# A change to a kernel

A Trainium2 kernel in raw Bass. Each change is traced through the code before it is run; then its result is given, and at the end why.

## The inputs

From the reference program:

~~~python
D_MODEL = 1024
BATCH = 1
SEQ = 1024
DEPTH = 1
BLOCK = 128
HEAD_DIM = 64
A_HEADS = 4
A_QK = 32
A_V = 2 * A_QK
B_QHEADS = 4
B_KVHEADS = 2
B_WINDOW = 128
C_PATTERNS = ((128, 1), (512, 4), (2048, 16))
C_HEADS = 4
D_HEADS = 4
D_TOPK_MAX = 256
IDX_HEADS = 8
IDX_DIM = 32
REL_BUCKETS = 32
REL_MAX_DIST = 2048
A_BIAS0 = 0
B_BIAS0 = A_BIAS0 + A_HEADS
C_BIAS0 = B_BIAS0 + B_QHEADS
D_BIAS0 = C_BIAS0 + len(C_PATTERNS) * C_HEADS
N_BIAS_HEADS = D_BIAS0 + D_HEADS
N_BRANCH = 4
BRANCH_WIDTH = 256
N_EXPERTS = 16
N_GROUPS = 4
EXPERTS_PER_GROUP = N_EXPERTS // N_GROUPS
TOP_K = 2
GROUP_SCORE_TOPK = 2
D_FF_EXPERT = 256
MOE_BLOCK = 128
DEEPNORM_ALPHA = (2 * DEPTH) ** 0.25
DEEPNORM_BETA = (8 * DEPTH) ** -0.25
IN_WIDTH = sum(w for _, w in IN_SPLITS)
kernel_name = 'hybrid_gated_four_mixer_deepnorm_moe'
_drawn_inputs = setup_inputs
def setup_inputs(seed: int = 0) -> dict:
    key = jax.random.key(seed)
    ks = jax.random.split(key, 21)
    L, D, E, F = DEPTH, D_MODEL, N_EXPERTS, D_FF_EXPERT
    def nrm(k, shape, s):
        return jax.random.normal(k, shape, jnp.float32) * s
    return {
        'x': nrm(ks[0], (BATCH, SEQ, D), 1.0),
        'c': nrm(ks[1], (BATCH, D), 1.0),
        'rel_table': nrm(ks[2], (REL_BUCKETS, N_BIAS_HEADS), 0.5),
        'w_router': nrm(ks[3], (D, E), D ** -0.5),
        'b_router': nrm(ks[4], (E,), 0.01),
        'w_ada': nrm(ks[5], (L, D, 6 * D), 0.1 * D ** -0.5),
        'b_ada': nrm(ks[6], (L, 6 * D), 0.01),
        'w_in': nrm(ks[7], (L, D, IN_WIDTH), D ** -0.5),
        'a_lambda_q': nrm(ks[8], (L, 2, A_QK), 0.1),
        'a_lambda_k': nrm(ks[9], (L, 2, A_QK), 0.1),
        'a_subln_g': 1.0 + nrm(ks[10], (L, A_V), 0.01),
        'b_sinks': nrm(ks[11], (L, B_QHEADS), 0.5),
        'w_branch': nrm(ks[12], (L, N_BRANCH, BRANCH_WIDTH, D), BRANCH_WIDTH ** -0.5),
        'w_out': nrm(ks[13], (L, D, D), DEEPNORM_BETA * D ** -0.5),
        'ln1_g': 1.0 + nrm(ks[14], (L, D), 0.01),
        'ln1_b': nrm(ks[15], (L, D), 0.01),
        'w_exp_gate': nrm(ks[16], (L, E, D, F), D ** -0.5),
        'w_exp_up': nrm(ks[17], (L, E, D, F), D ** -0.5),
        'w_exp_down': nrm(ks[18], (L, E, F, D), DEEPNORM_BETA * F ** -0.5),
        'ln2_g': 1.0 + nrm(ks[19], (L, D), 0.01),
        'ln2_b': nrm(ks[20], (L, D), 0.01),
    }
def setup_inputs(seed=0):
    import zlib
    import numpy as np
    out = dict(_drawn_inputs(seed))
    spreads = {}
    factors = {'a_subln_g': 7.229, 'b_sinks': 23.08, 'ln2_g': 32.247, 'ln2_b': 33.487}
    for name, (base, spread) in spreads.items():
        noise = np.random.default_rng([zlib.crc32(name.encode()), seed]).standard_normal(out[name].shape)
        drawn = base * np.exp(spread * noise) if base else spread * noise
        out[name] = __import__('jax').numpy.asarray(drawn.astype(out[name].dtype))
    for name, factor in factors.items():
        out[name] = (out[name] * factor).astype(out[name].dtype)
    return out
~~~

## The kernel

This version passes the check below. Parts that the changes do not touch are left out, as marked.

~~~python
import math
from contextlib import ExitStack
import numpy as np
import concourse.bass as bass
from concourse import mybir
F32 = mybir.dt.float32
ALU = mybir.AluOpType
ACT = mybir.ActivationFunctionType
AX = mybir.AxisListType
P = 128
D = 1024
S = 1024
KT = D // P
NT = S // P
HALF = 512
HD = 64
NE = 16
FF = 256
ALPHA = 2.0 ** 0.25
EPS = 1e-5
LAM0 = 0.8 - 0.6 * math.exp(0.0)
TOPK = 256
MASKED = -1.0e30
TAKEN = -3.0e38
LOWEST = -3.4e38
SPLITS = (("a_q", 256), ("a_k", 256), ("a_v", 256), ("b_q", 256), ("b_k", 128), ("b_v", 128),
          ("c_q", 768), ("c_k", 768), ("c_v", 768), ("d_q", 256), ("d_k", 64), ("d_v", 64),
          ("i_q", 256), ("i_k", 32), ("i_w", 8), ("gate", 4096))
COL = {}
for _n, _w in SPLITS:
    COL[_n] = sum(w for _, w in SPLITS[:len(COL)])
IN_WIDTH = sum(w for _, w in SPLITS)
TABLES = (("A", 0, 1024, 1023, 1, 1023), ("B", 4, 256, 255, 1, 127), ("C0", 8, 256, 255, 1, 128),
# ... lines 34 to 38 left out
TAB_W = _o
def table_constants():
    onehot = np.zeros((32, TAB_W), np.float32)
    mask = np.zeros((4, TAB_W), np.float32)
# ... lines 43 to 51 left out
    sel = np.zeros((4, 2, P), np.float32)
    for h in range(4):
        sel[h, h // 2, (h % 2) * 64:(h % 2) * 64 + 64] = 1.0
    blockones = np.zeros((P, P), np.float32)
    blockones[:64, :64] = blockones[64:, 64:] = 1.0 / 64
    tri = np.where(np.arange(P)[None, :] <= np.arange(P)[:, None], 0.0, MASKED).astype(np.float32)
    iota = np.broadcast_to(np.arange(16, dtype=np.float32) - 99.0, (P, 16)).copy()
    return dict(onehot=onehot, tabmask=mask, headsel=sel.reshape(4, 256), blockones=blockones,
                ident=np.eye(P, dtype=np.float32), causal=tri, iota=iota)
N_TAB = sum(-(-(x[2] + P) // HALF) for x in TABLES)
def build(nc, t, out, scratch):
    ctx = ExitStack()
    with ctx:
        def sb(name, shape, dt=F32):
            return ctx.enter_context(nc.sbuf_tensor(name, shape, dt))
        def sem(name):
            return ctx.enter_context(nc.semaphore(name))
        KB = 256
        uT_ = sb("uT", [P, KT, S])
        oT_ = sb("oT", [P, 4, 2, S])
        ring_ = sb("ring", [P, 2, KT * HALF])
        qkv_ = sb("qkv", [P, 32 * KB])
        strips_ = sb("strips", [P, 30 * KB])
        SR = sb("SR", [P, 4, S])
        PT = sb("PT", [P, 2, S])
        isel = sb("isel", [P, 4224])
        ident = sb("ident_sb", [P, P])
# ... lines 79 to 83 left out
        modT = sb("modT", [P, 48])
# ... lines 85 to 97 left out
        stats = sb("stats", [P, 2, 2, 6])
        mv = sb("mv", [P, 2, 2])
        sd = sb("sd", [P, 2])
        uT, oT = uT_, oT_
        ring = [ring_[:, i, :].rearrange("p (k n) -> p k n", k=KT) for i in range(2)]
        qT = qkv_[:, 0:2 * S].rearrange("p (a s) -> p a s", a=2)
        kT = qkv_[:, 2 * S:4 * S].rearrange("p (a s) -> p a s", a=2)
        V = qkv_[:, 4 * S:6 * S].rearrange("p (t n) -> p t n", t=NT)
# ... lines 106 to 109 left out
        yacc = xn
        x1 = oT_[:, :, :, :].rearrange("p a b s -> p (a b) s")
        vT = uT_
# ... lines 113 to 117 left out
        rows = strips_[:, 0:6 * S].rearrange("p (r s) -> p r s", r=6)
        pb = [ctx.enter_context(nc.psum_tensor(f"pb{i}", [P, HALF], F32)) for i in range(2)]
        psS = [ctx.enter_context(nc.psum_tensor(f"psS{i}", [P, S], F32)) for i in range(2)]
        psT = ctx.enter_context(nc.psum_tensor("psT", [P, S], F32))
        HSLOT = SR[:, 0:2, :].rearrange("p a (f s) -> p a f s", f=2)
        SIG = SR[:, 2:4, :].rearrange("p a (b s) -> p (a b) s", b=2)
        route = strips_[:, 6 * S:6 * S + 11 * P].rearrange("p (r t e) -> p r t e", r=11, t=NT)
        small = strips_[:, 6 * S + 11 * P:6 * S + 12 * P]
        pair = [(psT[:, 0:HALF], psT[:, HALF:S]), (pb[0][:], pb[1][:])]
# ... lines 127 to 160 left out
        y_ready, y_taken, x1_ready = sem("y_ready"), sem("y_taken"), sem("x1_ready")
        var_ready, sd_ready = sem("var_ready"), sem("sd_ready")
        logit_ready, logit_max, logit_exp, route_ready = (sem(n) for n in ("logit_ready", "logit_max", "logit_exp", "route_ready"))
        e_in, e_used = [sem("e_in0"), sem("e_in1")], sem("e_used")
        gu_ready, gu_taken, gsig_ready = sem("gu_ready"), sem("gu_taken"), sem("gsig_ready")
        h_ready, h_used = sem("h_ready"), sem("h_used")
        down_ready, down_taken = sem("down_ready"), sem("down_taken")
        fin_ready, out_done = sem("fin_ready"), sem("out_done")
        phase = sem("phase")
        dve_step, act_step = sem("dve_step"), sem("act_step")
        w = t["w_in"][0]
# ... lines 172 to 174 left out
        PROJ = {}
        def branch_chunks(name, q, k, v):
            PROJ[name] = len(chunks)
            chunks.append([(w, q, 256, 0)] + k)
            chunks.append([v])
# ... lines 180 to 187 left out
        ORDER = ("B", "C0", "C1", "C2", "A", "D")
        VCOLS = {"A": 256, "B": 128, "C0": 256, "C1": 256, "C2": 256, "D": 64}
        KCOLS = {"A": 2, "B": 2, "C0": 2, "C1": 2, "C2": 2, "D": 1}
        BASE = {"B": 0, "C0": 32, "C1": 64, "C2": 96, "A": 128, "D": 192}
        N_IDX = 8 * (NT - 2)
# ... lines 193 to 203 left out
        def pt_banks(k0, k1):
            return -(-(k1 - k0) // 4)
# ... lines 206 to 211 left out
        def bias_strip(name, h, n):
            if name in "AD":
                return stripAD[:, h, S - n:S]
            if name == "B":
                return stripB[:, h, 256 - n:256]
            g = int(name[1])
            return stripC[g][:, h, 256 - n:256] if g < 2 else stripC[g][:, h, 0:P]
        def idx_tile(j):
            at = sum((i + 1) * P for i in range(2, j))
            return isel[:, at:at + (j + 1) * P]
        def tile_tokens(ap, name, j):
            if name == "C1":
                return ap.rearrange("p (a r) -> p r a", r=4)[:, j // 2, (j % 2) * P:(j % 2) * P + P]
            if name == "C2":
                return ap.rearrange("p (a r) -> p r a", r=8)[:, j, :]
            return ap[:, j * P:(j + 1) * P]
        def half_in_order(dst, src, name, hf):
            if name in ("C1", "C2"):
                r = 4 if name == "C1" else 8
                n = HALF // r
                return (dst.rearrange("p (r a) -> p r a", r=r)[:, :, hf * n:(hf + 1) * n],
                        src.rearrange("p (a r) -> p r a", r=r))
            return dst[:, hf * HALF:(hf + 1) * HALF], src
        def rows_to_tokens(dst, src, name, hf):
            if name in ("C1", "C2"):
                r = 4 if name == "C1" else 8
                return (dst.rearrange("p (a r) -> p r a", r=r)[:, hf * r // 2:(hf + 1) * r // 2, :],
                        src.rearrange("p (r a) -> p r a", r=r // 2))
            return dst[:, hf * HALF:(hf + 1) * HALF], src
        RAW = {"A": 0, "B": 1, "C0": 2, "C1": 0, "C2": 3, "D": 3}
        def stand(eng, n):
            eng.drain().then_inc(phase, 1)
            eng.wait_ge(phase, 5 * n)
        onehot = SR[0:32, :, :].rearrange("p r s -> p (r s)")[:, 0:TAB_W]
        relt = PT[0:32, 0, 0:24]
        bcols = SR[:, 0:2, :].rearrange("p r (c n) -> p (r c n)", n=64)
        fac = [SR[0:4, g, :] for g in range(3)]
        fmax = SR[0:4, 3, :]
        fden = [PT[0:4, 0, :], PT[0:4, 1, :], bm[0:4, 0, :]]
        N_CONST = 15
        def down_w(e):
            return isel[:, (e % 2) * 2 * S:(e % 2 + 1) * 2 * S].rearrange("p (k n) -> p k n", k=2)
        OUTS = {"A": 16 + 6 + NT + 5 * (8 + NT + 32)}
        block = ctx.enter_context(nc.Block())
        @block.sync
        def _(sp):
            for a, b in ((ident[:], t["ident"]), (causal[:], t["causal"]), (bones[:], t["blockones"]),
# ... lines 259 to 267 left out
                         (sink[:], t["b_sinks"][0:1, :].broadcast_to([P, 4]))):
                sp.dma_start(a, b, allow_slow_non_contiguous=True).then_inc(const_in, 16)
            def chunk(n):
                if n >= 2:
                    sp.wait_ge(w_used, n - 1)
                for src, c0, wd, at in chunks[n]:
                    sp.dma_start(ring[n % 2][:, :, at:at + wd],
                                 src[:, c0:c0 + wd].rearrange("(k p) n -> p k n", p=P)).then_inc(w_landed[n % 2], 16)
            chunk(0)
            chunk(1)
# ... lines 278 to 286 left out
            def strip(dst, name, h, s):
                width = {x[0]: x[2] for x in TABLES}[name]
                c0 = TAB_OFF[name] + P - 1
                src = scratch["shifted"][h, 0:P * (TAB_W + P)].rearrange("(p n) -> p n", p=P)[:, c0:c0 + width]
                sp.dma_start(dst, src).then_inc(s, 16)
# ... lines 292 to 296 left out
            for n in range(2, PROJ["D"]):
                chunk(n)
                if n == 13:
                    sp.wait_ge(mod_ready, 1)
                    for r, c0 in ((0, 16), (1, 40)):
                        sp.dma_start(scratch["gates"][r].rearrange("(k p) -> p k", p=P), modT[:, c0:c0 + 8],
                                     allow_slow_non_contiguous=True).then_inc(gcols_out, 16)
            sp.wait_ge(a_biased, 1)
            for h in range(4):
# ... lines 306 to 310 left out
            for r, src in enumerate((scratch["gates"][0:1, :], t["ln1_g"], t["ln1_b"],
                                     scratch["gates"][1:2, :], t["ln2_g"], t["ln2_b"])):
                sp.dma_start(rows[:, r, :], src.broadcast_to([P, D])).then_inc(rows_in, 16)
            for d in range(KT):
                if d >= 2:
# ... lines 316 to 321 left out
                                 t["w_branch"][0, b, :, d * P:(d + 1) * P].rearrange("(k p) n -> p k n", p=P)
                                 ).then_inc(wb_in[d % 2], 16)
            stand(sp, 2)
            for hf in range(2):
                sp.dma_start(ring[hf], t["w_out"][0][:, hf * HALF:(hf + 1) * HALF]
                             .rearrange("(k p) n -> p k n", p=P)).then_inc(wo_in, 16)
            for j in range(NT):
                if j >= 2:
                    sp.wait_ge(x1_ready, j - 1)
                sp.dma_start(SR[:, j % 2, :], t["x"][0, j * P:(j + 1) * P, :]).then_inc(xr_in[j % 2], 16)
            stand(sp, 3)
            sp.dma_start(PT[:, 0, 0:P].rearrange("p (k e) -> p k e", k=KT),
                         t["w_router"].rearrange("(k p) e -> p k e", p=P)).then_inc(router_in, 16)
            sp.dma_start(PT[:, 0, P:P + NE], t["b_router"].rearrange("(a n) -> a n", a=1).broadcast_to([P, NE])
                         ).then_inc(router_in, 16)
            for e in range(NE):
                if e >= 2:
                    sp.wait_ge(e_used, e - 1)
                for at, name in ((0, "w_exp_gate"), (FF, "w_exp_up")):
                    sp.dma_start(ring[e % 2][:, :, at:at + FF],
                                 t[name][0, e].rearrange("(k p) n -> p k n", p=P)).then_inc(e_in[e % 2], 16)
                sp.dma_start(down_w(e), t["w_exp_down"][0, e].rearrange("(k p) n -> p k n", p=P)
                             ).then_inc(e_in[e % 2], 16)
            for j in range(NT):
                sp.wait_ge(fin_ready, j + 1)
                sp.dma_start(out[0, j * P:(j + 1) * P, :], yacc[:, j, :]).then_inc(out_done, 16)
            sp.wait_ge(out_done, 16 * NT)
        @block.tensor
        def _(pe):
            mm = nc.tensor.matmul
# ... lines 352 to 357 left out
            def landed(n):
                pe.wait_ge(w_landed[n % 2], 16 * sum(len(chunks[i]) for i in range(n % 2, n + 1, 2)))
            def bank():
                if n_out >= 2:
                    pe.wait_ge(out_taken, n_out - 1)
                return pb[n_out % 2]
            def norm_bank():
                if n_norm >= 2:
                    pe.wait_ge(norm_taken, n_norm - 1)
                return psT[:, (n_norm % 2) * HALF:(n_norm % 2 + 1) * HALF]
# ... lines 368 to 583 left out
                    last = mm(psT[:, j * NE:(j + 1) * NE], vT[:, k, j * P:(j + 1) * P],
                              PT[:, 0, k * NE:(k + 1) * NE], start=(k == 0), stop=(k == KT - 1))
            last.then_inc(logit_ready, 1)
            n = m = 0
            for e in range(NE):
                pe.wait_ge(e_in[e % 2], 48 * (e // 2 + 1))
                for hf in range(2):
                    for f in range(2):
                        if n >= 2:
                            pe.wait_ge(gu_taken, n - 1)
                        for g in range(2):
                            for k in range(KT):
                                last = mm(psS[n % 2][:, g * HALF:(g + 1) * HALF],
                                          ring[e % 2][:, k, g * FF + f * P:g * FF + (f + 1) * P],
                                          vT[:, k, hf * HALF:(hf + 1) * HALF], start=(k == 0), stop=(k == KT - 1))
                        last.then_inc(gu_ready, 1)
                        n += 1
                if e == 0:
                    pe.wait_ge(route_ready, 1)
                for hf in range(2):
                    pe.wait_ge(h_ready, 4 * e + 2 * hf + 2)
                    for j in range(4 * hf, 4 * hf + 4):
                        if m >= 2:
                            pe.wait_ge(down_taken, m - 1)
                        for c in range(2):
                            for f in range(2):
                                last = mm(pair[m % 2][c], HSLOT[:, hf, f, (j % 4) * P:(j % 4 + 1) * P],
                                          down_w(e)[:, f, c * HALF:(c + 1) * HALF], start=(f == 0), stop=(f == 1))
                        last.then_inc(down_ready, 1)
                        m += 1
                    pe.drain().then_inc(h_used, 1)
                pe.drain().then_inc(e_used, 1)
        @block.scalar
        def _(act):
            fn = nc.scalar.activation
            n_out = n_self = n_pt = n_vT = 0
            def take(dst, src, scale=1.0, bias=None):
                nonlocal n_out
                act.wait_ge(out_ready, n_out + 1)
                if bias is None:
                    ins = fn(dst, src, ACT.Copy, scale=scale)
                else:
                    ins = fn(dst, src, ACT.Identity, scale=scale, bias=bias)
                ins.then_inc(out_taken, 1)
                n_out += 1
            def nxt():
                return pb[n_out % 2]
            act.wait_ge(const_in, 16 * N_CONST)
            fn(cT[:, 1, :], cT[:, 0, :], ACT.Exp, scale=-1.0).then_inc(act_step, 1)
            act.wait_ge(lam_sum, 1)
            fn(lam[:, 0:2], psT[:, HALF:HALF + 2], ACT.Exp).then_inc(lam_exp, 1)
            act.wait_ge(mod_ready, 1)
            for k in range(KT):
                for hf in range(2):
# ... lines 638 to 682 left out
                def take_output(i):
                    h, j, k0, k1 = todo[i]
                    dst = tile_tokens(oT[:, RAW[name], h // 2, :], name, j)
                    take(dst[(h % 2) * 64:(h % 2) * 64 + 64], nxt()[0:64, 0:P])
# ... lines 687 to 712 left out
            def take_vT(j):
                nonlocal n_out
                for hf in range(2):
                    act.wait_ge(out_ready, n_out + 1)
                    for q in range(4):
                        k = 4 * hf + q
                        ins = fn(vT[:, k, j * P:(j + 1) * P], pb[n_out % 2][:, q * P:(q + 1) * P], ACT.Identity,
                                 scale=modT[:, 32 + k:33 + k], bias=modT[:, 24 + k:25 + k])
                    ins.then_inc(out_taken, 1)
                    n_out += 1
            for j in range(NT):
                act.wait_ge(var_ready, j + 1)
                fn(sd[:, 0:1], mv[:, 0, 1:2], ACT.Sqrt, bias=epsc[:]).then_inc(sd_ready, 1)
                if j >= 2:
                    take_vT(j - 2)
            take_vT(NT - 2)
            take_vT(NT - 1)
            stand(act, 3)
            act.wait_ge(logit_max, 1)
            fn(route[:, 0], route[:, 0], ACT.Exp).then_inc(logit_exp, 1)
            for n in range(4 * NE):
                act.wait_ge(gu_ready, n + 1)
                if n >= 2:
                    act.wait_ge(gu_taken, n - 1)
                fn(SIG[:, n % 2, :], psS[n % 2][:, 0:HALF], ACT.Sigmoid).then_inc(gsig_ready, 1)
            for j in range(NT):
                act.wait_ge(var_ready, NT + j + 1)
                fn(sd[:, 0:1], mv[:, 0, 1:2], ACT.Sqrt, bias=epsc[:]).then_inc(sd_ready, 1)
        @block.gpsimd
        def _(pool):
            pool.wait_ge(stripAD_in, 128)
            n = 0
            for j in range(2, NT):
                pool.wait_ge(sel_ready, j - 1)
                for h in range(4):
                    if n >= 2:
                        pool.wait_ge(biased, BASE["D"] + 8 + n - 1)
                    elif n == 0:
                        pool.wait_ge(norm_taken, 4 + 24 + 4)
                        pool.wait_ge(sum_done, 2)
                    wd = (j + 1) * P
                    nc.gpsimd.tensor_tensor(bm[:, n % 2, 0:wd], stripAD[:, h, S - wd:S], idx_tile(j), ALU.add
                                            ).then_inc(bm_ready, 1)
                    n += 1
            stand(pool, 1)
            stand(pool, 2)
            stand(pool, 3)
        @block.vector
        def _(dve):
            v = nc.vector
            n_self = 0
            def step(ins):
                nonlocal n_self
                n_self += 1
                ins.then_inc(dve_step, 1)
                dve.wait_ge(dve_step, n_self)
            v.memset(epsc[:], EPS)
            dve.wait_ge(const_in, 16 * N_CONST)
            v.memset(PT[0:32, 1, 0:P], 1.0)
            v.tensor_tensor(PT[0:32, 1, P:P + 2], lamq[:, 0, :], lamq[:, 1, :], ALU.mult).then_inc(lam_ops, 1)
            dve.wait_ge(act_step, 1)
            step(v.tensor_scalar(cT[:, 1, :], cT[:, 1, :], 1.0, None, ALU.add))
# ... lines 775 to 809 left out
            def top_k(j):
                acc = idx_tile(j)
                for _ in range(TOPK // 8):
                    step(v.max(top8[:], acc))
                    step(v.match_replace(acc, top8[:], acc, TAKEN))
                v.tensor_scalar(acc, acc, TAKEN, MASKED, ALU.not_equal, ALU.mult).then_inc(sel_ready, 1)
            n_norm = n_diff = 0
            def norm_src():
                nonlocal n_norm
                dve.wait_ge(norm_ready, n_norm + 1)
                n_norm += 1
                return psT[:, ((n_norm - 1) % 2) * HALF:((n_norm - 1) % 2 + 1) * HALF]
            TOPS = {"B": (2, 3), "C0": (4,), "C1": (5,), "C2": (6,), "A": (7,), "D": ()}
# ... lines 823 to 939 left out
            def layer_norm(dst, tmp, r, n):
                for hf in range(2):
                    ins = v.bn_stats(stats[:, 0, hf, :], tmp[:, hf * HALF:(hf + 1) * HALF])
                    step(ins)
                step(v.bn_aggr(mv[:, 0, :], stats[:, 0, :, :].rearrange("p a b -> p (a b)")))
                dve.sem_inc(var_ready, 1)
                dve.wait_ge(sd_ready, n + 1)
                step(v.reciprocal(sd[:, 1:2], sd[:, 0:1]))
                step(v.tensor_scalar(dst, tmp, mv[:, 0, 0:1], sd[:, 1:2], ALU.subtract, ALU.mult))
                step(v.tensor_tensor(dst, dst, rows[:, r, :], ALU.mult))
                return v.tensor_tensor(dst, dst, rows[:, r + 1, :], ALU.add)
# ... lines 951 to 963 left out
            R = [route[:, i] for i in range(11)]
# ... lines 965 to 977 left out
            for a in range(4):
                for b in range(a + 1, 4):
# ... lines 980 to 982 left out
                    first = False
            def first_best(mask, vals, n, tmp_):
                iot = iota[:, 0:n].unsqueeze(1).broadcast_to([P, NT, n])
                spread = c1.unsqueeze(2).broadcast_to([P, NT, n])
                step(v.tensor_reduce(c1, vals, AX.X, ALU.max))
                step(v.tensor_tensor(tmp_, vals, spread, ALU.is_equal))
                step(v.tensor_tensor(tmp_, tmp_, iot, ALU.mult))
                step(v.tensor_reduce(c1, tmp_, AX.X, ALU.min))
                step(v.tensor_tensor(mask, iot, spread, ALU.is_equal))
# ... lines 992 to 997 left out
            step(v.tensor_scalar(R[7], R[6], 2.0 * MASKED, None, ALU.mult))
            step(v.tensor_tensor(R[5], R[5], R[7], ALU.add))
            first_best(R[8], R[5], NE, R[4])
            step(v.tensor_tensor(R[6], R[6], R[8], ALU.add))
            step(v.tensor_tensor(R[6], R[6], R[0], ALU.mult))
            step(v.tensor_reduce(c1, R[6], AX.X, ALU.add))
            step(v.reciprocal(c1, c1))
            v.tensor_tensor(R[9], R[6], b3(c1), ALU.mult).then_inc(route_ready, 1)
            dve.wait_ge(route_ready, 1)
            m = 0
            def hidden(n):
                e, hf, f = n // 4, n // 2 % 2, n % 2
                dve.wait_ge(gsig_ready, n + 1)
                dve.wait_ge(gu_ready, n + 1)
                if e >= 1:
                    dve.wait_ge(h_used, 2 * (e - 1) + hf + 1)
                step(v.tensor_tensor(SIG[:, n % 2, :], psS[n % 2][:, 0:HALF], SIG[:, n % 2, :], ALU.mult))
                v.tensor_tensor(HSLOT[:, hf, f, :], psS[n % 2][:, HALF:S], SIG[:, n % 2, :], ALU.mult).then_inc(gu_taken, 1)
                dve.wait_ge(gu_taken, n + 1)
                dve.sem_inc(h_ready, 1)
            for e in range(NE):
                for n in range(4 * e, 4 * e + 4):
                    hidden(n)
                for j in range(NT):
                    dve.wait_ge(down_ready, m + 1)
                    for c in range(2):
                        y = yacc[:, j, c * HALF:(c + 1) * HALF]
                        if e == 0:
                            ins = v.tensor_scalar(y, pair[m % 2][c], R[9][:, j, e:e + 1], None, ALU.mult)
                        else:
                            ins = v.scalar_tensor_tensor(y, pair[m % 2][c], R[9][:, j, e:e + 1], y, ALU.mult, ALU.add)
                    ins.then_inc(down_taken, 1)
                    m += 1
            dve.wait_ge(down_taken, m)
            for j in range(NT):
                step(v.tensor_tensor(yacc[:, j, :], yacc[:, j, :], rows[:, 3, :], ALU.mult))
                step(v.scalar_tensor_tensor(tmp, x1[:, j, :], ALPHA, yacc[:, j, :], ALU.mult, ALU.add))
                layer_norm(yacc[:, j, :], tmp, 4, NT + j).then_inc(fin_ready, 1)
_INS = ['x', 'c', 'rel_table', 'w_router', 'b_router', 'w_ada', 'b_ada', 'w_in', 'a_lambda_q', 'a_lambda_k',
        'a_subln_g', 'b_sinks', 'w_branch', 'w_out', 'ln1_g', 'ln1_b', 'w_exp_gate', 'w_exp_up', 'w_exp_down',
        'ln2_g', 'ln2_b']
def kernel(**inputs):
# ... lines 1040 to 1044 left out
    t = {name: nc.dram_tensor(f"in_{name}", a.shape, mybir.dt.from_np(a.dtype), kind="ExternalInput").ap()
         for name, a in arrays.items()}
    out = nc.dram_tensor("out", (1, S, D), F32, kind="ExternalOutput").ap()
    scratch = {"gtab": nc.dram_tensor("gtab", (4, TAB_W), F32, kind="Internal").ap(),
               "shifted": nc.dram_tensor("shifted", (4, P * (TAB_W + P + 1)), F32, kind="Internal").ap(),
               "gates": nc.dram_tensor("gate_rows", (2, D), F32, kind="Internal").ap()}
    build(nc, t, out, scratch)
    r = run_bass_kernel_spmd(nc, [{f"in_{n}": a for n, a in arrays.items()}], core_ids=[0])
    return r.results[0]["out"]
~~~

## The check

Each version is built for the chip and then run in the instruction-level simulator with its race detector on. The run must end, and the outputs must be finite and agree with the reference within bounds. A version can fail by a data race, a semaphore race, a deadlock, NaN or inf, wrong values, a read of memory that it has not written, or a refusal by the build. The simulator fills memory that was never written with NaN and refuses most reads of bytes that still belong to an earlier tile. The race detector takes semaphore waits and drains, with what follows from them, as order. Queue order serves between TensorE's matmuls and transposes, except in the row-tile case below; on another engine it does not order a compute instruction's write after an earlier compute instruction's read, whatever the distance. It also counts as data races, when nothing orders them, two engines on one PSUM bank and 32-partition quadrant, reads included; two matmuls from different row tiles of one tiling mode into one bank and quadrant; and two Pool instructions in which different Q7 cores both read or both write the same 16 partitions, the cores being counted from each operand's start partition. A wait on an engine's compute instruction covers its earlier compute instructions. Most reads of SBUF or PSUM bytes last written under another tensor's name are refused, padding included.

## Change 1, to the kernel above

~~~diff
--- before.py
+++ after.py
@@ -16,6 +16,7 @@
 HD = 64
 NE = 16
 FF = 256
+NB = 2 * S // P + NE - 1
 ALPHA = 2.0 ** 0.25
 EPS = 1e-5
 LAM0 = 0.8 - 0.6 * math.exp(0.0)
@@ -56,7 +57,10 @@
     blockones[:64, :64] = blockones[64:, 64:] = 1.0 / 64
     tri = np.where(np.arange(P)[None, :] <= np.arange(P)[:, None], 0.0, MASKED).astype(np.float32)
     iota = np.broadcast_to(np.arange(16, dtype=np.float32) - 99.0, (P, 16)).copy()
-    return dict(onehot=onehot, tabmask=mask, headsel=sel.reshape(4, 256), blockones=blockones,
+    p = np.arange(P, dtype=np.float32)
+    return dict(before=(p[:, None] < p[None, :]).astype(np.float32), ones=np.ones((P, P), np.float32),
+                iota_row=np.broadcast_to(p, (P, P)).copy(),
+                token_id=(p[:, None] + P * np.arange(NT, dtype=np.float32)[None, :]), onehot=onehot, tabmask=mask, headsel=sel.reshape(4, 256), blockones=blockones,
                 ident=np.eye(P, dtype=np.float32), causal=tri, iota=iota)
 N_TAB = sum(-(-(x[2] + P) // HALF) for x in TABLES)
 def build(nc, t, out, scratch):
@@ -98,6 +102,10 @@
         stats = sb("stats", [P, 2, 2, 6])
         mv = sb("mv", [P, 2, 2])
         sd = sb("sd", [P, 2])
+        slot_idx = sb("slot_idx", [P, NB], mybir.dt.int32)
+        slot_now = sb("slot_now", [P, 2], mybir.dt.int32)
+        block_expert = sb("block_expert", [P, NB], mybir.dt.int32)
+        dest_idx = sb("dest_idx", [P, 2 * NT], mybir.dt.int32)
         uT, oT = uT_, oT_
         ring = [ring_[:, i, :].rearrange("p (k n) -> p k n", k=KT) for i in range(2)]
         qT = qkv_[:, 0:2 * S].rearrange("p (a s) -> p a s", a=2)
@@ -119,8 +127,12 @@
         pb = [ctx.enter_context(nc.psum_tensor(f"pb{i}", [P, HALF], F32)) for i in range(2)]
         psS = [ctx.enter_context(nc.psum_tensor(f"psS{i}", [P, S], F32)) for i in range(2)]
         psT = ctx.enter_context(nc.psum_tensor("psT", [P, S], F32))
-        HSLOT = SR[:, 0:2, :].rearrange("p a (f s) -> p a f s", f=2)
-        SIG = SR[:, 2:4, :].rearrange("p a (b s) -> p (a b) s", b=2)
+        XG, XT, YB = (qkv_[:, 2 * i * S:2 * (i + 1) * S].rearrange("p (r s) -> p r s", r=2) for i in range(3))
+        SIG, HN, HT = (qkv_[:, 6 * S + i * HALF:6 * S + (i + 1) * HALF].rearrange("p (r s) -> p r s", r=2) for i in range(3))
+        before, ones, iota_row = (SR[:, 3, i * P:(i + 1) * P] for i in range(3))
+        token_id = SR[:, 3, 3 * P:3 * P + NT]
+        onehots = SR[:, 0:2, :].rearrange("p r s -> p (r s)")
+        block_hot = SR[:, 2, 0:2 * NT * NB].rearrange("p (c b) -> p c b", b=NB)
         route = strips_[:, 6 * S:6 * S + 11 * P].rearrange("p (r t e) -> p r t e", r=11, t=NT)
         small = strips_[:, 6 * S + 11 * P:6 * S + 12 * P]
         pair = [(psT[:, 0:HALF], psT[:, HALF:S]), (pb[0][:], pb[1][:])]
@@ -161,11 +173,23 @@
         y_ready, y_taken, x1_ready = sem("y_ready"), sem("y_taken"), sem("x1_ready")
         var_ready, sd_ready = sem("var_ready"), sem("sd_ready")
         logit_ready, logit_max, logit_exp, route_ready = (sem(n) for n in ("logit_ready", "logit_max", "logit_exp", "route_ready"))
-        e_in, e_used = [sem("e_in0"), sem("e_in1")], sem("e_used")
-        gu_ready, gu_taken, gsig_ready = sem("gu_ready"), sem("gu_taken"), sem("gsig_ready")
-        h_ready, h_used = sem("h_ready"), sem("h_used")
-        down_ready, down_taken = sem("down_ready"), sem("down_taken")
-        fin_ready, out_done = sem("fin_ready"), sem("out_done")
+        moe_const_in = sem("moe_const_in")
+        counts_in, ranks = sem("counts_in"), sem("ranks")
+        hots_ready, slot_sum = sem("hots_ready"), sem("slot_sum")
+        slots_ready = sem("slots_ready")
+        e_in = [sem("e_in0"), sem("e_in1")]
+        xg_in = [sem("xg_in0"), sem("xg_in1")]
+        x1_out = sem("x1_out")
+        xt_ready, xt_taken = sem("xt_ready"), sem("xt_taken")
+        gu_ready, gsig_ready, h_ready = sem("gu_ready"), sem("gsig_ready"), sem("h_ready")
+        ht_ready, ht_taken = sem("ht_ready"), sem("ht_taken")
+        down_ready, yb_ready = sem("down_ready"), sem("yb_ready")
+        yb_out = [sem("yb_out0"), sem("yb_out1")]
+        pick_in = [sem(f"pick_in{i}") for i in range(4)]
+        y_added = sem("y_added")
+        fin_ready = sem("fin_ready")
+        out_done = [sem("out_done0"), sem("out_done1")]
+        silu_ready, pool_step, gather_go = sem("silu_ready"), sem("pool_step"), sem("gather_go")
         phase = sem("phase")
         dve_step, act_step = sem("dve_step"), sem("act_step")
         w = t["w_in"][0]
@@ -242,6 +266,14 @@
         def stand(eng, n):
             eng.drain().then_inc(phase, 1)
             eng.wait_ge(phase, 5 * n)
+        picks = qkv_[:, 0:4 * S].rearrange("p (r s) -> p r s", r=4)
+        ytmp = SR[:, 0:2, :]
+        yout = qkv_[:, 4 * S:6 * S].rearrange("p (r s) -> p r s", r=2)
+        picked = strips_[:, 6 * S + 7 * P:6 * S + 8 * P]
+        earlier = PT[:, 1, 0:(NT + 1) * NE]
+        topw, rank, blk, moved = (PT[:, 1, 2 * P + 2 * NT * i:2 * P + 2 * NT * (i + 1)] for i in range(4))
+        blk_sum = PT[:, 1, 3 * P:3 * P + NB]
+        blk_cmp = PT[:, 1, HALF:HALF + NB * NE].rearrange("p (b e) -> p b e", e=NE)
         onehot = SR[0:32, :, :].rearrange("p r s -> p (r s)")[:, 0:TAB_W]
         relt = PT[0:32, 0, 0:24]
         bcols = SR[:, 0:2, :].rearrange("p r (c n) -> p (r c n)", n=64)
@@ -249,8 +281,15 @@
         fmax = SR[0:4, 3, :]
         fden = [PT[0:4, 0, :], PT[0:4, 1, :], bm[0:4, 0, :]]
         N_CONST = 15
-        def down_w(e):
-            return isel[:, (e % 2) * 2 * S:(e % 2 + 1) * 2 * S].rearrange("p (k n) -> p k n", k=2)
+        def down_w(r):
+            return isel[:, r * 2 * S:(r + 1) * 2 * S].rearrange("p (k n) -> p k n", k=2)
+        def blocks(eng, step_of):
+            step_of(0, 0, 0)
+            step_of(1, 1, 1)
+            with eng.Fori(1, NB // 2) as i:
+                step_of(i * 2, 0, 2)
+                step_of(i * 2 + 1, 1, 3)
+            step_of(NB - 1, 0, NB - 1)
         OUTS = {"A": 16 + 6 + NT + 5 * (8 + NT + 32)}
         block = ctx.enter_context(nc.Block())
         @block.sync
@@ -322,30 +361,40 @@
                                  t["w_branch"][0, b, :, d * P:(d + 1) * P].rearrange("(k p) n -> p k n", p=P)
                                  ).then_inc(wb_in[d % 2], 16)
             stand(sp, 2)
+            for dst, name in ((before, "before"), (ones, "ones"), (iota_row, "iota_row"), (token_id, "token_id")):
+                sp.dma_start(dst, t[name]).then_inc(moe_const_in, 16)
             for hf in range(2):
                 sp.dma_start(ring[hf], t["w_out"][0][:, hf * HALF:(hf + 1) * HALF]
                              .rearrange("(k p) n -> p k n", p=P)).then_inc(wo_in, 16)
             for j in range(NT):
                 if j >= 2:
                     sp.wait_ge(x1_ready, j - 1)
+                    sp.dma_start(scratch["x1"][(j - 2) * P:(j - 1) * P, :], x1[:, j - 2, :]).then_inc(x1_out, 16)
                 sp.dma_start(SR[:, j % 2, :], t["x"][0, j * P:(j + 1) * P, :]).then_inc(xr_in[j % 2], 16)
+            for j in (NT - 2, NT - 1):
+                sp.wait_ge(x1_ready, j + 1)
+                sp.dma_start(scratch["x1"][j * P:(j + 1) * P, :], x1[:, j, :]).then_inc(x1_out, 16)
             stand(sp, 3)
             sp.dma_start(PT[:, 0, 0:P].rearrange("p (k e) -> p k e", k=KT),
                          t["w_router"].rearrange("(k p) e -> p k e", p=P)).then_inc(router_in, 16)
             sp.dma_start(PT[:, 0, P:P + NE], t["b_router"].rearrange("(a n) -> a n", a=1).broadcast_to([P, NE])
                          ).then_inc(router_in, 16)
-            for e in range(NE):
-                if e >= 2:
-                    sp.wait_ge(e_used, e - 1)
+            sp.wait_ge(slots_ready, 1)
+            def load_weights(b, r, least):
+                if least >= 2:
+                    sp.wait_ge(down_ready, b - 1)
+                e = sp.value_load(block_expert[0:1, bass.ds(b, 1)], min_val=0, max_val=NE - 1)
                 for at, name in ((0, "w_exp_gate"), (FF, "w_exp_up")):
-                    sp.dma_start(ring[e % 2][:, :, at:at + FF],
-                                 t[name][0, e].rearrange("(k p) n -> p k n", p=P)).then_inc(e_in[e % 2], 16)
-                sp.dma_start(down_w(e), t["w_exp_down"][0, e].rearrange("(k p) n -> p k n", p=P)
-                             ).then_inc(e_in[e % 2], 16)
+                    sp.dma_start(ring[r][:, :, at:at + FF],
+                                 t[name][0, bass.ds(e, 1), :, :].rearrange("e (k p) n -> p (e k) n", p=P)).then_inc(e_in[r], 16)
+                sp.dma_start(down_w(r), t["w_exp_down"][0, bass.ds(e, 1), :, :].rearrange("e (k p) n -> p (e k) n", p=P)
+                             ).then_inc(e_in[r], 16)
+            blocks(sp, load_weights)
             for j in range(NT):
                 sp.wait_ge(fin_ready, j + 1)
-                sp.dma_start(out[0, j * P:(j + 1) * P, :], yacc[:, j, :]).then_inc(out_done, 16)
-            sp.wait_ge(out_done, 16 * NT)
+                sp.dma_start(out[0, j * P:(j + 1) * P, :], yout[:, j % 2, :]).then_inc(out_done[j % 2], 16)
+            for o in out_done:
+                sp.wait_ge(o, 16 * NT // 2)
         @block.tensor
         def _(pe):
             mm = nc.tensor.matmul
@@ -584,35 +633,56 @@
                     last = mm(psT[:, j * NE:(j + 1) * NE], vT[:, k, j * P:(j + 1) * P],
                               PT[:, 0, k * NE:(k + 1) * NE], start=(k == 0), stop=(k == KT - 1))
             last.then_inc(logit_ready, 1)
-            n = m = 0
-            for e in range(NE):
-                pe.wait_ge(e_in[e % 2], 48 * (e // 2 + 1))
-                for hf in range(2):
+            pe.wait_ge(moe_const_in, 64)
+            pe.wait_ge(counts_in, 1)
+            mm(pb[0][:, 0:P], before, picked, start=True, stop=False)
+            mm(pb[0][:, 0:P], ones, earlier[:, 0:P], start=False, stop=True)
+            mm(pb[0][:, P:P + NE], ones, earlier[:, P:P + NE], start=True, stop=True).then_inc(ranks, 1)
+            pe.wait_ge(hots_ready, 1)
+            for c in range(2 * NT):
+                last = mm(pb[1][:, 0:NB], onehots[:, c * P:(c + 1) * P], block_hot[:, c, :],
+                          start=(c == 0), stop=(c == 2 * NT - 1))
+            last.then_inc(slot_sum, 1)
+            pe.wait_ge(slots_ready, 1)
+            def rows_T(b, r, least):
+                pe.wait_ge(xg_in[r], (b // 2 + 1) * 16 if isinstance(b, int) else b * 8 + (16 - 8 * r))
+                if least >= 1:
+                    pe.wait_ge(xt_taken, b)
+                for k in range(KT):
+                    last = nc.tensor.transpose(psT[:, k * P:(k + 1) * P], XG[:, r, k * P:(k + 1) * P], ident[:])
+                last.then_inc(xt_ready, 1)
+            def gate_up(b, r, least):
+                pe.wait_ge(e_in[r], (b // 2 + 1) * 48 if isinstance(b, int) else b * 24 + (48 - 24 * r))
+                pe.wait_ge(xt_taken, b + 1)
+                if least >= 2:
+                    pe.wait_ge(ht_taken, b - 1)
+                for k in range(KT):
+                    last = mm(pb[r][:], XT[:, r, k * P:(k + 1) * P], ring[r][:, k, :], start=(k == 0), stop=(k == KT - 1))
+                last.then_inc(gu_ready, 1)
+            def hidden_T(b, r):
+                pe.wait_ge(h_ready, b + 1)
+                for f in range(2):
+                    last = nc.tensor.transpose(pb[r][:, f * P:(f + 1) * P], HN[:, r, f * P:(f + 1) * P], ident[:])
+                last.then_inc(ht_ready, 1)
+            def down(b, r, least):
+                pe.wait_ge(ht_taken, b + 1)
+                if least >= 2:
+                    pe.wait_ge(yb_ready, b - 1)
+                for c in range(2):
                     for f in range(2):
-                        if n >= 2:
-                            pe.wait_ge(gu_taken, n - 1)
-                        for g in range(2):
-                            for k in range(KT):
-                                last = mm(psS[n % 2][:, g * HALF:(g + 1) * HALF],
-                                          ring[e % 2][:, k, g * FF + f * P:g * FF + (f + 1) * P],
-                                          vT[:, k, hf * HALF:(hf + 1) * HALF], start=(k == 0), stop=(k == KT - 1))
-                        last.then_inc(gu_ready, 1)
-                        n += 1
-                if e == 0:
-                    pe.wait_ge(route_ready, 1)
-                for hf in range(2):
-                    pe.wait_ge(h_ready, 4 * e + 2 * hf + 2)
-                    for j in range(4 * hf, 4 * hf + 4):
-                        if m >= 2:
-                            pe.wait_ge(down_taken, m - 1)
-                        for c in range(2):
-                            for f in range(2):
-                                last = mm(pair[m % 2][c], HSLOT[:, hf, f, (j % 4) * P:(j % 4 + 1) * P],
-                                          down_w(e)[:, f, c * HALF:(c + 1) * HALF], start=(f == 0), stop=(f == 1))
-                        last.then_inc(down_ready, 1)
-                        m += 1
-                    pe.drain().then_inc(h_used, 1)
-                pe.drain().then_inc(e_used, 1)
+                        last = mm(psS[r][:, c * HALF:(c + 1) * HALF], HT[:, r, f * P:(f + 1) * P],
+                                  down_w(r)[:, f, c * HALF:(c + 1) * HALF], start=(f == 0), stop=(f == 1))
+                last.then_inc(down_ready, 1)
+            def pe_block(b, r, least):
+                if least < NB - 1:
+                    rows_T(b + 1, 1 - r, least + 1)
+                gate_up(b, r, least)
+                if least >= 1:
+                    down(b - 1, 1 - r, least - 1)
+                hidden_T(b, r)
+            rows_T(0, 0, 0)
+            blocks(pe, pe_block)
+            down(NB - 1, 0, NB - 1)
         @block.scalar
         def _(act):
             fn = nc.scalar.activation
@@ -730,11 +800,34 @@
             stand(act, 3)
             act.wait_ge(logit_max, 1)
             fn(route[:, 0], route[:, 0], ACT.Exp).then_inc(logit_exp, 1)
-            for n in range(4 * NE):
-                act.wait_ge(gu_ready, n + 1)
-                if n >= 2:
-                    act.wait_ge(gu_taken, n - 1)
-                fn(SIG[:, n % 2, :], psS[n % 2][:, 0:HALF], ACT.Sigmoid).then_inc(gsig_ready, 1)
+            def take_rows(b, r, least):
+                act.wait_ge(xt_ready, b + 1)
+                if least >= 2:
+                    act.wait_ge(gu_ready, b - 1)
+                for k in range(KT):
+                    ins = fn(XT[:, r, k * P:(k + 1) * P], psT[:, k * P:(k + 1) * P], ACT.Identity,
+                             scale=modT[:, 32 + k:33 + k], bias=modT[:, 24 + k:25 + k])
+                ins.then_inc(xt_taken, 1)
+            def store_results(b, r):
+                act.wait_ge(yb_ready, b + 1)
+                act.dma_start(scratch["yb"][bass.ds(b * P, P), :] if not isinstance(b, int) else
+                              scratch["yb"][b * P:(b + 1) * P, :], YB[:, r, :]).then_inc(yb_out[r], 16)
+            def act_block(b, r, least):
+                if least < NB - 1:
+                    take_rows(b + 1, 1 - r, least + 1)
+                act.wait_ge(gu_ready, b + 1)
+                if least >= 2:
+                    act.wait_ge(h_ready, b - 1)
+                fn(SIG[:, r, :], pb[r][:, 0:FF], ACT.Sigmoid).then_inc(gsig_ready, 1)
+                act.wait_ge(ht_ready, b + 1)
+                if least >= 2:
+                    act.wait_ge(down_ready, b - 1)
+                fn(HT[:, r, :], pb[r][:, 0:FF], ACT.Copy).then_inc(ht_taken, 1)
+                if least >= 1:
+                    store_results(b - 1, 1 - r)
+            take_rows(0, 0, 0)
+            blocks(act, act_block)
+            store_results(NB - 1, 0)
             for j in range(NT):
                 act.wait_ge(var_ready, NT + j + 1)
                 fn(sd[:, 0:1], mv[:, 0, 1:2], ACT.Sqrt, bias=epsc[:]).then_inc(sd_ready, 1)
@@ -757,6 +850,28 @@
             stand(pool, 1)
             stand(pool, 2)
             stand(pool, 3)
+            pool.wait_ge(x1_out, 16 * NT)
+            pool.wait_ge(slots_ready, 1)
+            def gather_rows(b, r, least):
+                if least >= 2:
+                    pool.wait_ge(xt_ready, b - 1)
+                idx = slot_idx[:, b:b + 1] if isinstance(b, int) else slot_idx[:, bass.ds(b, 1)]
+                nc.gpsimd.tensor_copy(slot_now[:, r:r + 1], idx).then_inc(pool_step, 1)
+                pool.wait_ge(pool_step, b + 1)
+                pool.sem_inc(gather_go, 1)
+                nc.gpsimd.indirect_dma_start(XG[:, r, :], None, scratch["x1"],
+                                             bass.IndirectOffsetOnAxis(ap=slot_now[:, r:r + 1], axis=0)
+                                             ).then_inc(xg_in[r], 16)
+            blocks(pool, gather_rows)
+            pool.wait_ge(yb_out[0], 16 * (NB // 2 + 1))
+            pool.wait_ge(yb_out[1], 16 * (NB // 2))
+            for c in range(2 * NT):
+                j, m = c // 2, c % 2
+                if c >= 4:
+                    pool.wait_ge(y_added, c // 2 - 1)
+                nc.gpsimd.indirect_dma_start(picks[:, c % 4, :], None, scratch["yb"],
+                                             bass.IndirectOffsetOnAxis(ap=dest_idx[:, 8 * m + j:8 * m + j + 1], axis=0)
+                                             ).then_inc(pick_in[c % 4], 16)
         @block.vector
         def _(dve):
             v = nc.vector
@@ -998,41 +1113,89 @@
             step(v.tensor_scalar(R[7], R[6], 2.0 * MASKED, None, ALU.mult))
             step(v.tensor_tensor(R[5], R[5], R[7], ALU.add))
             first_best(R[8], R[5], NE, R[4])
-            step(v.tensor_tensor(R[6], R[6], R[8], ALU.add))
-            step(v.tensor_tensor(R[6], R[6], R[0], ALU.mult))
-            step(v.tensor_reduce(c1, R[6], AX.X, ALU.add))
+            for m, mask in ((0, R[6]), (1, R[8])):
+                step(v.tensor_tensor(R[4], mask, R[0], ALU.mult))
+                step(v.tensor_reduce(topw[:, 8 * m:8 * m + 8], R[4], AX.X, ALU.add))
+            step(v.tensor_tensor(c1, topw[:, 0:8], topw[:, 8:16], ALU.add))
             step(v.reciprocal(c1, c1))
-            v.tensor_tensor(R[9], R[6], b3(c1), ALU.mult).then_inc(route_ready, 1)
-            dve.wait_ge(route_ready, 1)
-            m = 0
-            def hidden(n):
-                e, hf, f = n // 4, n // 2 % 2, n % 2
-                dve.wait_ge(gsig_ready, n + 1)
-                dve.wait_ge(gu_ready, n + 1)
-                if e >= 1:
-                    dve.wait_ge(h_used, 2 * (e - 1) + hf + 1)
-                step(v.tensor_tensor(SIG[:, n % 2, :], psS[n % 2][:, 0:HALF], SIG[:, n % 2, :], ALU.mult))
-                v.tensor_tensor(HSLOT[:, hf, f, :], psS[n % 2][:, HALF:S], SIG[:, n % 2, :], ALU.mult).then_inc(gu_taken, 1)
-                dve.wait_ge(gu_taken, n + 1)
-                dve.sem_inc(h_ready, 1)
-            for e in range(NE):
-                for n in range(4 * e, 4 * e + 4):
-                    hidden(n)
-                for j in range(NT):
-                    dve.wait_ge(down_ready, m + 1)
-                    for c in range(2):
-                        y = yacc[:, j, c * HALF:(c + 1) * HALF]
-                        if e == 0:
-                            ins = v.tensor_scalar(y, pair[m % 2][c], R[9][:, j, e:e + 1], None, ALU.mult)
-                        else:
-                            ins = v.scalar_tensor_tensor(y, pair[m % 2][c], R[9][:, j, e:e + 1], y, ALU.mult, ALU.add)
-                    ins.then_inc(down_taken, 1)
-                    m += 1
-            dve.wait_ge(down_taken, m)
+            for m in range(2):
+                step(v.tensor_tensor(topw[:, 8 * m:8 * m + 8], topw[:, 8 * m:8 * m + 8], c1, ALU.mult))
+            step(v.tensor_tensor(R[7], R[6], R[8], ALU.add))
+            step(v.memset(earlier[:, 0:NE], 0.0))
             for j in range(NT):
-                step(v.tensor_tensor(yacc[:, j, :], yacc[:, j, :], rows[:, 3, :], ALU.mult))
-                step(v.scalar_tensor_tensor(tmp, x1[:, j, :], ALPHA, yacc[:, j, :], ALU.mult, ALU.add))
-                layer_norm(yacc[:, j, :], tmp, 4, NT + j).then_inc(fin_ready, 1)
+                ins = v.tensor_tensor(earlier[:, (j + 1) * NE:(j + 2) * NE], earlier[:, j * NE:(j + 1) * NE],
+                                      R[7][:, j, :], ALU.add)
+                if j < NT - 1:
+                    step(ins)
+            ins.then_inc(counts_in, 1)
+            dve.wait_ge(moe_const_in, 64)
+            dve.wait_ge(ranks, 1)
+            step(v.tensor_copy(R[1], pb[0][:, 0:P].rearrange("p (t e) -> p t e", t=NT)))
+            cnt, nblk, bend, tmp16 = (small[:, 16 * i:16 * i + 16] for i in range(1, 5))
+            step(v.tensor_copy(cnt, pb[0][:, P:P + NE]))
+            step(v.tensor_scalar(nblk, cnt, 0.0, None, ALU.is_gt))
+            for m in range(1, NT):
+                step(v.scalar_tensor_tensor(nblk, cnt, float(m * P), nblk, ALU.is_gt, ALU.add))
+            src, dst = nblk, bend
+            step(v.tensor_copy(bend, nblk))
+            for sh in (1, 2, 4, 8):
+                step(v.tensor_copy(tmp16, bend))
+                step(v.tensor_tensor(bend[:, sh:NE], tmp16[:, sh:NE], tmp16[:, 0:NE - sh], ALU.add))
+            step(v.tensor_tensor(blk_cmp, bend.unsqueeze(1).broadcast_to([P, NB, NE]),
+                                 iota_row[:, 0:NB].unsqueeze(2).broadcast_to([P, NB, NE]), ALU.is_le))
+            step(v.tensor_reduce(blk_sum, blk_cmp, AX.X, ALU.add))
+            step(v.tensor_scalar(blk_sum, blk_sum, float(NE - 1), None, ALU.min))
+            step(v.tensor_copy(block_expert[:], blk_sum))
+            step(v.tensor_tensor(tmp16, bend, nblk, ALU.subtract))
+            for m, mask in ((0, R[6]), (1, R[8])):
+                step(v.tensor_tensor(R[4], mask, R[1], ALU.mult))
+                step(v.tensor_reduce(rank[:, 8 * m:8 * m + 8], R[4], AX.X, ALU.add))
+                step(v.tensor_tensor(R[4], mask, tmp16.unsqueeze(1).broadcast_to([P, NT, NE]), ALU.mult))
+                step(v.tensor_reduce(blk[:, 8 * m:8 * m + 8], R[4], AX.X, ALU.add))
+            step(v.tensor_scalar(moved, rank, float(P), None, ALU.is_ge))
+            for m in range(2, NT):
+                step(v.scalar_tensor_tensor(moved, rank, float(m * P), moved, ALU.is_ge, ALU.add))
+            step(v.scalar_tensor_tensor(rank, moved, -float(P), rank, ALU.mult, ALU.add))
+            step(v.tensor_tensor(blk, blk, moved, ALU.add))
+            step(v.scalar_tensor_tensor(moved, blk, float(P), rank, ALU.mult, ALU.add))
+            step(v.tensor_copy(dest_idx[:], moved))
+            for c in range(2 * NT):
+                j = c % NT
+                v.tensor_scalar(onehots[:, c * P:(c + 1) * P], iota_row, rank[:, c:c + 1], None, ALU.is_equal)
+                ins = v.tensor_scalar(block_hot[:, c, :], iota_row[:, 0:NB], blk[:, c:c + 1], token_id[:, j:j + 1],
+                                      ALU.is_equal, ALU.mult)
+            ins.then_inc(hots_ready, 1)
+            dve.wait_ge(slot_sum, 1)
+            v.tensor_copy(slot_idx[:], pb[1][:, 0:NB]).then_inc(slots_ready, 1)
+            def results(b, r, least):
+                dve.wait_ge(down_ready, b + 1)
+                if least >= 2:
+                    dve.wait_ge(yb_out[r], b // 2 * 16 if isinstance(b, int) else b * 8 - 8 * r)
+                v.tensor_copy(YB[:, r, :], psS[r][:]).then_inc(yb_ready, 1)
+            def dve_block(b, r, least):
+                dve.wait_ge(gsig_ready, b + 1)
+                v.tensor_tensor(SIG[:, r, :], pb[r][:, 0:FF], SIG[:, r, :], ALU.mult).then_inc(silu_ready, 1)
+                dve.wait_ge(silu_ready, b + 1)
+                if least >= 2:
+                    dve.wait_ge(ht_ready, b - 1)
+                v.tensor_tensor(HN[:, r, :], pb[r][:, FF:2 * FF], SIG[:, r, :], ALU.mult).then_inc(h_ready, 1)
+                if least >= 1:
+                    results(b - 1, 1 - r, least - 1)
+            blocks(dve, dve_block)
+            results(NB - 1, 0, NB - 1)
+            for j in range(NT):
+                q = (2 * j) % 4
+                y = ytmp[:, j % 2, :]
+                dve.wait_ge(pick_in[q], 16 * (j // 2 + 1))
+                step(v.tensor_scalar(y, picks[:, q, :], topw[:, j:j + 1], None, ALU.mult))
+                dve.wait_ge(pick_in[q + 1], 16 * (j // 2 + 1))
+                v.scalar_tensor_tensor(y, picks[:, q + 1, :], topw[:, 8 + j:9 + j], y, ALU.mult, ALU.add).then_inc(y_added, 1)
+                dve.wait_ge(y_added, j + 1)
+                step(v.tensor_tensor(y, y, rows[:, 3, :], ALU.mult))
+                step(v.scalar_tensor_tensor(y, x1[:, j, :], ALPHA, y, ALU.mult, ALU.add))
+                if j >= 2:
+                    dve.wait_ge(out_done[j % 2], 16 * (j // 2))
+                layer_norm(yout[:, j % 2, :], y, 4, NT + j).then_inc(fin_ready, 1)
 _INS = ['x', 'c', 'rel_table', 'w_router', 'b_router', 'w_ada', 'b_ada', 'w_in', 'a_lambda_q', 'a_lambda_k',
         'a_subln_g', 'b_sinks', 'w_branch', 'w_out', 'ln1_g', 'ln1_b', 'w_exp_gate', 'w_exp_up', 'w_exp_down',
         'ln2_g', 'ln2_b']
@@ -1047,6 +1210,8 @@
     out = nc.dram_tensor("out", (1, S, D), F32, kind="ExternalOutput").ap()
     scratch = {"gtab": nc.dram_tensor("gtab", (4, TAB_W), F32, kind="Internal").ap(),
                "shifted": nc.dram_tensor("shifted", (4, P * (TAB_W + P + 1)), F32, kind="Internal").ap(),
+               "x1": nc.dram_tensor("x1_rows", (S, D), F32, kind="Internal").ap(),
+               "yb": nc.dram_tensor("block_results", (NB * P, D), F32, kind="Internal").ap(),
                "gates": nc.dram_tensor("gate_rows", (2, D), F32, kind="Internal").ap()}
     build(nc, t, out, scratch)
     r = run_bass_kernel_spmd(nc, [{f"in_{n}": a for n, a in arrays.items()}], core_ids=[0])
~~~

### Trace

1. The diff, in order.
 - `NB` = 2·1024/128 + 15 = 31. Constants `before`, `ones`, `iota_row`, `token_id` are added.
 - New int32 tiles `slot_idx`, `slot_now`, `block_expert`, `dest_idx`.
 - XG, XT, YB, SIG, HN, HT are placed in `qkv_`; constants and one-hots in SR; routing scratch in PT[:,1].
 - The MoE semaphores are replaced; `blocks` runs blocks 0, 1, a `Fori` loop, then 30.
 - SP: constant loads, `x1` stores, expert weights by register, output stores.
 - PE: rank and slot sums, then `rows_T`, `gate_up`, `down`, `hidden_T` on psT, pb and psS.
 - ACT: `take_rows`, Sigmoid, HT copy, `store_results`.
 - Pool: gathers from `x1`, then from `yb`.
 - DVE: top-2 weights, slot tables, `dve_block`, `results`, the final sum.
 - DRAM `x1` and `yb` are added.

2. Do the views fit? In `qkv_` (8192 words), XG/XT/YB take 0:6144, and SIG/HN/HT take 512 each up to 7680. `block_hot` is 16·31 = 496 words of a 1024-word row. In PT[:,1], `earlier` is 0:144, the four 16-word vectors 256:320, `blk_sum` 384:415, `blk_cmp` 512:1008. `down_w` reaches 4096 of 4224. `picked` is strips row 7 of `route`, which is R[7]. The new tiles add 320 bytes per partition, too little to sum. Whether `tmp` or `xn` meets SR row 3 is decided by lines left out.

3. Are the routing numbers right? With `before[k,m] = k<m`, the first matmul counts earlier partitions, and `ones` times `earlier[:,0:128]` adds earlier tiles. A third matmul with `start=True` lands in the same bank, at columns 128:144. The Trainium skill's PSUM page says such a start clears bits, not data, and the first group is finished; it closes. `nblk` starts at cnt>0 and adds cnt>128m for m=1..7, giving the ceiling. At most 31 blocks arise. `bend` is an inclusive scan; `blk_sum` counts ends ≤ b and is clamped to 15.

4. Who makes `slot_idx` and its relatives? `counts_in` follows the last `earlier` write and, as a DVE increment, covers the stepped R[7]. `hots_ready` covers all one-hot writes. `slots_ready` follows the copy from pb[1] and covers `block_expert` and `dest_idx`. SP, PE and Pool all wait for it. Empty slots gather token 0, in bounds, and no `dest_idx` points at them.

5. Do the block counts agree? `Fori(1, 15)` gives i=1..14, hence b=2..29, then 30. `xg_in` for b=2: 2·8+16 = 32; for b=3: 24+8 = 32; both mean two gathers in that slot. `e_in` for b=2: 48+48 = 96; for b=3: 72+24 = 96. `yb_out` for b=4 gives 32, two stores of slot 0. Each in-flight slot has its own DMA semaphore, so no early fill arises.

6. Could the engines block each other? At b=0, PE does `rows_T(0)`, `rows_T(1)` after xt_taken 1, `gate_up(0)`, then waits h_ready 1. ACT takes rows 0 and 1, waits gu_ready 1, gives gsig; DVE gives h_ready 1. PE transposes HN and ACT takes it. At b=1 PE runs `down(0)` before `hidden_T(1)`; DVE's `results(0)` comes after h_ready 2, ACT's store after yb_ready 1. No cycle. At b=30, `rows_T(31)` is skipped and `down(30)` runs after the loop.

7. The argument `least` is a static lower bound that decides which waits are emitted. Calls on the previous block pass `least - 1`. In the loop body the even step has `least=2`, so `down(b - 1, 1 - r, least - 1)` gets 1 and emits no `yb_ready` wait, on every trip. Does that leave psS[1] open? At b=4, `down(3)` overwrites psS[1], last read by `results(1)`. PE has already run `hidden_T(3)`, which waits h_ready ≥ 4. DVE produces that increment in `dve_block(3)`, after `results(1)` in `dve_block(2)`. A wait covers DVE's earlier instructions, so the missing wait is implied. The same chain holds at b=28. Closed.

8. The same question for `results(b - 1, 1 - r, least - 1)` on DVE. Its guard is `if least >= 2: dve.wait_ge(yb_out[r], ...)`, protecting `YB[:, r, :]` from being rewritten while ACT's DMA still reads it. By hand:
 - b=1: `results(0, 0, 0)`, first use of slot 0.
 - b=2 (i=1): `results(1, 1, 1)`, first use of slot 1; no wait needed.
 - b=3: `results(2, 0, 2)` waits yb_out[0] ≥ 16, store 0 complete.
 - b=4 (i=2): `results(3, 1, 1)` emits no wait, then `v.tensor_copy(YB[:, 1, :], psS[1][:])`.
 
 Slot 1 was the source of block 1's store, issued by `store_results(1, 1)` in `act_block(2)`.

9. Is that store's completion known to DVE some other way? The store itself raises only `yb_out[1]`. In the loop, DVE's waits on `yb_out` come only from odd steps and concern slot 0; at b=3 the threshold 16 means store 0. Pool waits on `yb_out[1]` only after all blocks. Waits on h_ready, gsig_ready or down_ready can show at most that ACT issued the DMA. The Trainium skill's DMA page says that completion is not FIFO per issuing engine and that landing is shown by the full semaphore increment, so issue does not prove the read is over. The last odd call, `results(29, 1, 29)`, has its wait (224), but results(3), (5), up to (27) lack theirs. The overwrite of YB slot 1 is therefore unordered with the DMA read, on every schedule.

10. Other slots. XT slot: `take_rows(b+1, 1-r, least+1)` has bound 3 or 4 in the loop, so gu_ready is waited. HT waits down_ready b-1; HN waits ht_ready b-1; SIG waits h_ready b-1. XG and `slot_now` wait xt_ready b-1, which follows the gather's landing. Weight slots wait down_ready b-1. pb[r] is taken by ACT, DVE, PE and ACT in turn by gsig, h and ht.

11. The tail. Pool's two `yb_out` waits total 16·16 and 16·15, matching 31 stores. `picks` slot reuse at c=4 waits y_added ≥ 1. `yout` waits out_done[j%2] ≥ 16·(j//2). These close.

12. Weighing: one fault is found, YB slot 1 rewritten by `results(3)` while block 1's store has no completion wait. It is certain to be unordered, and values may still come out finite and right. No earlier refusal, hang or unwritten read appears in the printed lines. The forecast is a data race on `qkv_`'s YB region between DVE and the ACT-issued DMA, in the second loop trip.

Verdict before the run: it fails with a data race (chance of passing: 4 in 100).

### Result

The version failed with a data race.

~~~text
RaceCondition: Single-core race (core 0)
WRITE(qkv) without proper synchronization with prior op READ(qkv) that updates yb_out1 to 16, but this WRITE only waited on yb_out1 >= 0. The prior op is SDMA packets on HWDGE queue of Activation (qActDynamicHW) engines 0,1,2,3,4,5,6,7,8,9,10,11,12,13,14,15 (#1 on engine 0).
Prior Instruction I-7821 : ACT DMACopy out=[dt.float32@block_results_set:R[Activation_tmp_7819][[1024, 128], [1, 1024]], R64[Activation_bcreg1_lo:Activation_bcreg1_hi]] in=[dt.float32@qkv_set+5120:[[8192, 128], [1, 1024]], R64[Activation_bcreg1_lo:Activation_bcreg1_hi]] queue=qActDynamicHW mode=Copy oob_is_err=True cce_op=AluOpType.bypass single_packet=False ant_dge_precooked=True  update:S[yb_out1]+=16
Current Instruction I-11268 : DVE TensorCopy wait:S[down_ready]>=R[DVE_tmp_11256] out=[dt.float32@qkv_set+5120:[[8192, 128], [1, 1024]]] in=[dt.float32@psS1_set:[[1024, 128], [1, 1024]]]  update:S[yb_ready]++1
~~~

## Trying a fix

Steps 8 and 9 found it: I-11268 is `results(3, 1, 1)` rewriting YB slot 1, word 5120, and I-7821 is block 1's store. `yb_out1` at 16 belongs to the store, 0 to the write. A repair must emit the wait on every loop trip.

~~~diff
--- before.py
+++ after.py
@@ -1170,5 +1170,5 @@
             def results(b, r, least):
                 dve.wait_ge(down_ready, b + 1)
-                if least >= 2:
+                if least >= 2 or not isinstance(b, int):
                     dve.wait_ge(yb_out[r], b // 2 * 16 if isinstance(b, int) else b * 8 - 8 * r)
                 v.tensor_copy(YB[:, r, :], psS[r][:]).then_inc(yb_ready, 1)
~~~

Every call of `results` inside the loop now waits. For slot 1 the thresholds are 0, 16, 32 up to 208 at blocks 1, 3, 5 to 27: each counts exactly the earlier stores of that slot. Block b's own store follows `yb_ready`, so no cycle appears and its increment is ordered after the wait. New are a wait for 0 in the first trip and one more register expression. The untested tail could still hide a fault, but passing is likely. Chance of passing: 88 in 100.

The patched version passed the check.

The run confirms that the added wait cures the fault, on the simulator's schedule; the patched version was not run on a chip. It takes away the overlap of a slot's rewrite with the store still reading it, which was the fault; the wait for 0 orders nothing. In `down` the like guard needs no mending, by step 7.

## Why change 1 failed

The rule comes from the code: a rewrite of a `YB` slot must wait until the store reading that slot has raised `yb_out`. A Python guard in a `Fori` body is decided once, when the body is built.

Before the change no DMA read a buffer that was refilled with expert results. DVE summed them into `yacc`, and SP stored each tile after `fin_ready`, with no later rewrite.

A chip is exposed too. The Trainium skill's DMA page says that only the full semaphore increment shows that data has landed, so the copy may change rows still being stored. Corruption itself was not shown by a run.

The trace in hindsight. The forecast of the failure was right. The message names no loop trip, but `yb_out1` at 16 marks block 1's store, and `results(3, 1, 1)` is the first call to rewrite its slot. Steps 8 and 9 decided it, and they hold.

Step 2 left the place of `tmp` and `xn` against SR row 3 to omitted lines. The patched version keeps that placement and passes, so the check found no clash there.

To carry over. When a guard chosen while the code is built decides whether a loop body contains a wait, evaluate it for the call on the previous block too. A bound that holds for the first trip then removes the wait from every trip, which is a fault where no other wait orders the reuse. A compute instruction that rewrites a buffer read by an ACT-issued DMA, as here, needs a wait that shows the end of that read, such as one on the DMA's completion semaphore; the DMA's issue is not enough.
